# A change to a kernel

A Trainium2 kernel in Tile for eight cores. Each change is traced through the code before it is run; then its result is given, and at the end why.

## The inputs

From the reference program:

~~~python
D_MODEL = 2048
BATCH = 1
SEQ = 256
DEPTH = 1
D_CONV = 1024
CONV_K = 3
N_HEADS = 16
N_KV_HEADS = 4
HEAD_DIM = 64
D_ATTN = N_HEADS * HEAD_DIM
D_KV = N_KV_HEADS * HEAD_DIM
D_MIX = D_CONV + D_ATTN
D_IN = 3 * D_CONV + D_ATTN + 2 * D_KV
WINDOW = 128
ATTN_BLOCK = 128
N_GROUPS = 4
EXPERTS_PER_GROUP = 8
N_EXPERTS = N_GROUPS * EXPERTS_PER_GROUP
TOP_K = 2
D_EXPERT = 512
MOE_BLOCK = 256
PLE_DIM = 256
EPS = 1e-6
NEG_INF = -1e30
kernel_name = "hymba_conv_swa_hiermoe_ple"
_drawn_inputs = setup_float32
def setup_float32(seed: int = 0) -> dict:
    key = jax.random.key(0)
    ks = jax.random.split(key, 24)
    f32 = jnp.float32
    def nrm(k, shape, scale):
        return jax.random.normal(k, shape, f32) * scale
    def gain(k, shape):
        return 1.0 + 0.02 * jax.random.normal(k, shape, f32)
    L = DEPTH
    return {
        "x": nrm(ks[0], (BATCH, SEQ, D_MODEL), 1.0),
        "p": nrm(ks[1], (DEPTH, BATCH, SEQ, PLE_DIM), 1.0),
        "norm_mix": gain(ks[2], (L, D_MODEL)),
        "w_in": nrm(ks[3], (L, D_MODEL, D_IN), D_MODEL ** -0.5),
        "conv_w": nrm(ks[4], (L, CONV_K, D_CONV), CONV_K ** -0.5),
        "q_norm": gain(ks[5], (L, HEAD_DIM)),
        "k_norm": gain(ks[6], (L, HEAD_DIM)),
        "sinks": nrm(ks[7], (L, N_HEADS), 0.5),
        "out_norm_conv": gain(ks[8], (L, D_CONV)),
        "out_norm_attn": gain(ks[9], (L, D_ATTN)),
        "w_out": nrm(ks[10], (L, D_MIX, D_MODEL), D_MIX ** -0.5),
        "norm_ffn": gain(ks[11], (L, D_MODEL)),
        "w_group": nrm(ks[12], (L, D_MODEL, N_GROUPS), D_MODEL ** -0.5),
        "b_group": nrm(ks[13], (L, N_GROUPS), 0.01),
        "w_router": nrm(ks[14], (L, D_MODEL, N_EXPERTS), D_MODEL ** -0.5),
        "b_router": nrm(ks[15], (L, N_EXPERTS), 0.01),
        "w_gate": nrm(ks[16], (L, N_EXPERTS, D_MODEL, D_EXPERT), D_MODEL ** -0.5),
        "w_up": nrm(ks[17], (L, N_EXPERTS, D_MODEL, D_EXPERT), D_MODEL ** -0.5),
        "w_down": nrm(ks[18], (L, N_EXPERTS, D_EXPERT, D_MODEL), D_EXPERT ** -0.5),
        "norm_ple": gain(ks[19], (L, D_MODEL)),
        "w_ple_gate": nrm(ks[20], (L, D_MODEL, D_MODEL), D_MODEL ** -0.5),
        "w_ple": nrm(ks[21], (L, PLE_DIM, D_MODEL), PLE_DIM ** -0.5),
    }
def setup_float32(seed=0):
    import zlib
    import numpy as np
    out = dict(_drawn_inputs(seed))
    spreads = {}
    factors = {'q_norm': 8.535,
     'k_norm': 9.678,
     'out_norm_conv': 9.261,
     'b_group': 35.029,
     'b_router': 25.957,
     'norm_ple': 64.0,
     'sinks': 8.0,
     'out_norm_attn': 7.223,
     'norm_ffn': 4.246}
    for name, (base, spread) in spreads.items():
        noise = np.random.default_rng([zlib.crc32(name.encode()), seed]).standard_normal(out[name].shape)
        drawn = base * np.exp(spread * noise) if base else spread * noise
        out[name] = __import__('jax').numpy.asarray(drawn.astype(out[name].dtype))
    for name, factor in factors.items():
        out[name] = (out[name] * factor).astype(out[name].dtype)
    return out
def setup_inputs():
    return {k: jnp.asarray(v).astype(jnp.bfloat16) for k, v in setup_float32(0).items()}
~~~

## The kernel

This version passes the check below. Parts that the changes do not touch are left out, as marked.

~~~python
import numpy as np
import concourse.bass as bass
from concourse import mybir
from concourse.masks import make_identity
BF = mybir.dt.bfloat16
F32 = mybir.dt.float32
U32 = mybir.dt.uint32
ALU = mybir.AluOpType
ACT = mybir.ActivationFunctionType
AX = mybir.AxisListType
GROUPS = [list(range(8))]
CORES = ("core_a", "core_b", "hbm")
EPS = 1e-6
CAP = 32
OVERFLOW = (32, 144)
OVW = 112
D = 2048
KT = D // 128
AG1W = 129
LGW = 41
OUTSTANDING = 3
def input_shard_spec():
    return {
        "w_out": (None, None, CORES),
        "norm_ffn": (None, CORES),
        "w_group": (None, CORES, None),
        "w_router": (None, CORES, None),
        "w_gate": (None, CORES, None, None),
        "w_up": (None, CORES, None, None),
        "w_down": (None, CORES, None, None),
        "norm_ple": (None, CORES),
        "w_ple_gate": (None, None, CORES),
        "w_ple": (None, None, CORES),
    }
def kernel(tc, ins, outs):
    nc = tc.nc
    out = outs[0]
    V, S, G, PE = nc.vector, nc.scalar, nc.gpsimd, nc.tensor
    slopes = (2.0 ** (-8.0 * np.arange(1, 17, dtype=np.float64) / 16)).astype(np.float32)
    slp = nc.inline_tensor(-slopes.reshape(1, 16), name="slope_tab")
    pid = nc.partition_id()
    import contextlib
    with contextlib.ExitStack() as st:
        pool = lambda name, **k: st.enter_context(tc.sbuf_pool(name=name, bufs=1, **k))
        const = pool("const")
        big = pool("big")
        work = pool("work")
        rF, rT, rA, rB, rC, rO = (pool(n) for n in ("rF", "rT", "rA", "rB", "rC", "rO"))
        ps = st.enter_context(tc.psum_pool(name="ps", bufs=1))
        wslot = [[big.tile([128, 16, 512], BF, name="wg0"), big.tile([128, 16, 512], BF, name="wu0"),
                  big.tile([128, 4, 2048], BF, name="wd0")],
                 [big.tile([128, 16, 512], BF, name="wg1"), big.tile([128, 16, 512], BF, name="wu1"), None],
                 [None, None, None]]
        wo = rO.tile([128, 16, 256], BF, name="wo", offset=0)
        def bank(i):
            return dict(tag=f"B{i % 2}", bufs=1)
        def warm(n, moving, **where):
            pwm = ps.tile([128, 512], F32, name="pwm", **where)
            for _ in range(n):
                last = PE.matmul(pwm[:], identb[:], moving, start=True, stop=True)
            return last
        chain = []
        def load(dst, src, outstanding=OUTSTANDING):
            ins_ = nc.sync.dma_start(out=dst, in_=src)
            if len(chain) >= outstanding:
                tc.add_manual_dep(ins_.ins, chain[-outstanding].ins.name,
                                  mybir.DependencyInfo(mybir.DependencyClass.Sync, mybir.DependencyReason.DATA),
                                  reason="bounded DMA queue")
            chain.append(ins_)
        x_sb = rF.tile([128, 2, D], BF, name="x_sb", offset=0)
        win = rF.tile([128, 16, 768], BF, name="win", offset=8192)
        w_in = ins["w_in"][0].rearrange("(p c) n -> p c n", c=16)
        xr = ins["x"][0].rearrange("(t p) d -> p t d", p=128)
        for t in range(2):
            load(x_sb[:, t, :], xr[:, t, :])
        role, sub = pid >> 2, pid & 3
        less = role * sub * 192
        why = "the core index is below 8"
        off_c = nc.s_assert_within(sub * 256 + role * 3072 + 1024 - less, 1024, 4288, skip_runtime_bounds_check_because=why)
        off_b = nc.s_assert_within(sub * 256 + role * 4160 - less, 0, 4352, skip_runtime_bounds_check_because=why)
        load(win[:, :, 0:256], w_in[:, :, bass.ds(pid * 256 + 2048, 256)])
        load(win[:, :, 512:768], w_in[:, :, bass.ds(off_c, 256)])
        load(win[:, :, 256:512], w_in[:, :, bass.ds(off_b, 256)])
# ... lines 84 to 86 left out
        def load_w(e, i, tile):
            src = ins[("w_gate", "w_up", "w_down")[i]][0][e].rearrange("(c p) n -> p c n", p=128)
            for j in range(4):
                pc = (slice(None), slice(None), slice(j * 512, (j + 1) * 512)) if i == 2 else \
                     (slice(None), slice(j * 4, (j + 1) * 4), slice(None))
                load(tile[pc], src[pc])
# ... lines 93 to 95 left out
        load_w(1, 1, wslot[1][1])
        fms = tc.manual_schedule(engines={mybir.EngineType.PE, mybir.EngineType.DVE, mybir.EngineType.Activation,
                                          mybir.EngineType.Pool})
        fms.__enter__()
        ident = const.tile([128, 128], F32, name="ident")
        identb = const.tile([128, 128], BF, name="identb")
        make_identity(nc, ident[:])
        V.tensor_copy(identb[:], ident[:])
        onesf = const.tile([128, 128], F32, name="onesf")
        onesb = const.tile([128, 128], BF, name="onesb")
        V.memset(onesf[:], 1.0)
        V.memset(onesb[:], 1.0)
        def small(shape, src, name, eng=nc.scalar, dt=BF, slow=False):
            t = const.tile(shape, dt, name=name)
            eng.dma_start(out=t[:], in_=src, allow_slow_non_contiguous=True) if slow else eng.dma_start(out=t[:], in_=src)
            return t
        gmix_b = small([128, 16], ins["norm_mix"][0].rearrange("(p c) -> p c", c=16), "gmix_b")
        vrow = const.tile([8, 512], BF, name="vrow")
        brow = const.tile([1, 424], BF, name="brow")
# ... lines 115 to 120 left out
        def columns(rows, half, name):
            pv = ps.tile([128, 2, 8], BF, name="pv", tag="A", bufs=4)
            for j in range(2):
                PE.transpose(pv[:, j, 0:rows], vrow[0:rows, half * 256 + j * 128:half * 256 + (j + 1) * 128], identb[0:rows, 0:rows])
            v = const.tile([128, 2, 8], F32, name=name)
            V.tensor_copy(v[:, :, 0:rows], pv[:, :, 0:rows])
            return v
        def everywhere(lo, hi, name):
            pbc = ps.tile([128, hi - lo], F32, name="pbc", tag="A", bufs=4)
            PE.matmul(pbc[:], onesb[0:1, :], brow[:, lo:hi], start=True, stop=True)
            v = const.tile([128, hi - lo], BF, name=name)
            V.tensor_copy(v[:], pbc[:])
            return v
        nslope = small([128, 4], slp[0][bass.ds(sub * 4, 4)].partition_broadcast(128), "nslope", eng=G, dt=F32)
        snk_b = small([128, 4], ins["sinks"][0][bass.ds(sub * 4, 4)].partition_broadcast(128), "snk_b", eng=G)
        ctab = const.tile([128, 608], F32, name="ctab")
        def iota(cols, step, base, mul):
            G.iota(ctab[:, cols], pattern=[[step, cols.stop - cols.start]], base=base, channel_multiplier=mul,
                   allow_small_or_imprecise_dtypes=True)
        def keep(cols, step, mul, op, fill):
            G.affine_select(out=ctab[:, cols], in_=ctab[:, cols], compare_op=op, fill=fill, base=0,
                            pattern=[[step, cols.stop - cols.start]], channel_multiplier=mul)
# ... lines 143 to 153 left out
        nh = const.tile([128, 16], F32, name="nh")
        V.memset(nh[:], -0.5)
        def nhalf(shape):
            m = nh[:, 0:int(np.prod(shape[1:]))]
            return m if len(shape) == 2 else m.rearrange("p (a b) -> p a b", a=shape[1])
        def rsq(dst, src, n):
            V.tensor_scalar(dst, src, 1.0 / n, EPS, op0=ALU.mult, op1=ALU.add)
            G.tensor_tensor(dst, dst, nhalf(dst.shape), op=ALU.pow)
        def cvt(src, shape, name):
            t = const.tile(shape, F32, name=name)
            V.tensor_copy(t[:], src[:])
            return t
        gmix = cvt(gmix_b, [128, 16], "gmix")
        xhi = rF.tile([128, 16, 256], BF, name="xhi", offset=32768)
        xlo = rF.tile([128, 16, 256], BF, name="xlo", offset=40960)
        pts = []
        for cg in range(4):
            pt = ps.tile([128, 4, 256], BF, name="pt", **(dict(tag="T", bufs=2) if cg < 2 else bank(cg)))
# ... lines 172 to 184 left out
        xs_b = const.tile([128, 2, 256], BF, name="xs_b")
        ssx = work.tile([128, 2], F32, name="ssx")
        for t in range(2):
            junk = rA.tile([128, D], BF, name=f"junk{t}", offset=4096 * t)
            S.activation(junk[:], x_sb[:, t, :], ACT.Square, accum_out=ssx[:, t:t + 1])
        V.tensor_copy(xs_b[:], x_sb[:, :, bass.ds(pid * 256, 256)])
        rx = work.tile([128, 2], F32, name="rx")
        rsq(rx[:], ssx[:], D)
        snk = cvt(snk_b, [128, 4], "snk")
        fms.__exit__(None, None, None)
        yT = rF.tile([128, 2, 256], F32, name="yT", offset=6144)
        pay = {(j, t): rT.tile([128, AG1W], F32, name=f"pay1{j}{t}", offset=14336 + 544 * (2 * j + t))
               for j in range(2) for t in range(2)}
        def payload(j, g, sq_off):
            sqy = rT.tile([128, 256], F32, name=f"sqy{j}", offset=sq_off)
            S.activation(sqy[:], yT[:, j, :], ACT.Square)
            pss = ps.tile([128, 2], F32, name="pss", tag="T", bufs=2)
            for t in range(2):
                ts = slice(t * 128, (t + 1) * 128)
                PE.matmul(pss[:, t:t + 1], sqy[:, ts], onesf[:, 0:1], start=True, stop=True)
                payb = pay[j, t][:].bitcast(BF)
                V.tensor_scalar(payb[:, 0:128], yT[:, j, ts], g[:, j:j + 1], None, op0=ALU.mult)
                V.scalar_tensor_tensor(payb[:, 128:256], yT[:, j, ts], g[:, j:j + 1], payb[:, 0:128],
                                       op0=ALU.mult, op1=ALU.subtract)
                V.tensor_copy(pay[j, t][:, 128:129], pss[:, t:t + 1])
        with tc.If(pid < 4) as cmp:
            R = rT.tile([128, 2, 256], F32, name="R", offset=0)
            def proj(col):
                pc = ps.tile([128, 256], F32, name=f"pc{col}", tag="A", bufs=4)
                for c in range(16):
                    for k, xx in enumerate((xhi, xlo)):
                        PE.matmul(pc[:], win[:, c, col:col + 128], xx[:, c, :],
                                  start=(c == 0 and k == 0), stop=(c == 15 and k == 1))
                return pc
            hcs = rT.tile([128, 2, 256], F32, name="hcs", offset=2048)
            us = rT.tile([128, 2, 264], F32, name="us", offset=4096)
            zs = rT.tile([128, 2, 256], F32, name="zs", offset=6240)
# ... lines 222 to 226 left out
            pR = ps.tile([128, 256], F32, name="pR", **bank(0))
            for t in range(2):
                dg = work.tile([128, 128], F32, name=f"dg{t}")
# ... lines 230 to 233 left out
            for j in range(2):
# ... lines 235 to 237 left out
                V.tensor_scalar(z, u[:, 0:256], vmix[:, j, 0:1], None, op0=ALU.mult)
                V.scalar_tensor_tensor(z, u[:, 1:257], vmix[:, j, 1:2], z, op0=ALU.mult, op1=ALU.add)
                V.scalar_tensor_tensor(z, u[:, 2:258], vmix[:, j, 2:3], z, op0=ALU.mult, op1=ALU.add)
                V.tensor_tensor(z, z, R[:, 0], op=ALU.mult)
            for j in range(2):
                V.tensor_tensor(yT[:, j, :], proj(256 + j * 128)[:], zs[:, j, :], op=ALU.mult)
                payload(j, gc, 8320 + 1024 * j)
        with cmp.Else():
            bias = rF.tile([128, 4, 384], F32, name="bias", offset=0)
            for hh in range(4):
                V.tensor_scalar(bias[:, hh, :], ctab[:, 0:384], nslope[:, hh:hh + 1], None, op0=ALU.mult)
            r64 = work.tile([128, 2], F32, name="r64")
            V.tensor_tensor(r64[:], rx[:], rx[:], op=ALU.mult)
            V.tensor_scalar(r64[:], r64[:], 1.0 / 64, None, op0=ALU.mult)
            def proj(t, cols, n, **where):
                pq = ps.tile([128, n], F32, name="pq", **where)
                for c in range(16):
                    for k, xx in enumerate((xhi, xlo)):
                        PE.matmul(pq[:], xx[:, c, t * 128:(t + 1) * 128], win[:, c, cols],
                                  start=(c == 0 and k == 0), stop=(c == 15 and k == 1))
                return pq
            def norm(dst, ssum, n):
                V.tensor_tensor(dst, ssum, r64[:].unsqueeze(2).to_broadcast([128, 2, n]), op=ALU.mult)
                V.tensor_scalar(dst, dst, EPS, None, op0=ALU.add)
                G.tensor_tensor(dst, dst, nhalf(dst.shape), op=ALU.pow)
                V.tensor_tensor(dst, dst, rx[:].unsqueeze(2).to_broadcast([128, 2, n]), op=ALU.mult)
            q_sb = rT.tile([128, 2, 256], F32, name="q_sb", offset=6144)
            sq = rT.tile([128, 2, 256], F32, name="sq", offset=8192)
            k2 = rT.tile([128, 2, 2, 64], F32, name="k2", offset=10240)
            vd = rF.tile([128, 2, 64], F32, name="vd", offset=7168)
            ssq = work.tile([128, 2, 4], F32, name="ssq")
            ssk = work.tile([128, 2, 1], F32, name="ssk")
            rq = work.tile([128, 2, 4], F32, name="rq")
            rk = work.tile([128, 2, 1], F32, name="rk")
            pq = [proj(t, slice(0, 256), 256, tag="A", bufs=4) for t in range(2)]
            for t in range(2):
                S.activation(sq[:, t], pq[t][:], ACT.Square)
                V.tensor_reduce(ssq[:, t], sq[:, t].rearrange("p (h d) -> p h d", d=64), axis=AX.X, op=ALU.add)
            norm(rq[:], ssq[:], 4)
            ga = columns(5, 0, "vmix2")[:, :, 4]
            qk_b = everywhere(296, 424, "qk_b")
            gqk = work.tile([128, 64], F32, name="gqk")
# ... lines 280 to 284 left out
            qT = rT.tile([128, 2, 256], F32, name="qT", offset=12288)
            kT = rF.tile([128, 256], F32, name="kT", offset=6144)
            pkv = [proj(t, slice(448, 576), 128, **bank(t)) for t in range(2)]
            pqT = ps.tile([128, 2, 256], F32, name="pqT", tag="T", bufs=2)
# ... lines 289 to 292 left out
            for t in range(2):
                skj = work.tile([128, 64], F32, name="skj", tag="skj", bufs=2)
# ... lines 295 to 297 left out
            pkT = ps.tile([128, 256], F32, name="pkT", tag="T", bufs=2)
# ... lines 299 to 303 left out
            sc = rT.tile([128, 4, 384], F32, name="sc", offset=0)
            mx = work.tile([128, 4, 2], F32, name="mx")
            nmx = work.tile([128, 4, 2], F32, name="nmx")
            den = work.tile([128, 4, 2], F32, name="den")
            es = work.tile([128, 4, 2], F32, name="es")
            blocks = (slice(0, 128), slice(128, 384))
            for hh in range(4):
                psc = ps.tile([128, 384], F32, name="psc", tag="A", bufs=4)
# ... lines 312 to 314 left out
                for b, cols in enumerate(blocks):
                    V.tensor_tensor_reduce(sc[:, hh, cols], psc[:, cols], bias[:, hh, cols], 1.0, snk[:, hh:hh + 1],
                                           ALU.add, ALU.max, mx[:, hh, b:b + 1])
                V.tensor_scalar(nmx[:, hh], mx[:, hh], -1.0, None, op0=ALU.mult)
                for b, cols in enumerate(blocks):
# ... lines 320 to 322 left out
            pT = rT.tile([128, 4, 3, 128], F32, name="pT", offset=6144)
            yn = rT.tile([128, 2, 256], F32, name="yn", offset=12288)
            sqn = work.tile([128, 256], F32, name="sqn")
            for hh in range(4):
                j = hh // 2
                ppt = ps.tile([128, 3, 128], F32, name="ppt", **bank(hh))
                for i in range(3):
                    PE.transpose(ppt[:, i, :], sc[:, hh, i * 128:(i + 1) * 128], ident[:])
                (S.copy if hh % 2 else V.tensor_copy)(pT[:, hh], ppt[:])
                V.tensor_tensor(den[:, hh], den[:, hh], es[:, hh], op=ALU.add)
                V.reciprocal(den[:, hh], den[:, hh])
                po = ps.tile([128, 2, 64], F32, name="po", tag="A", bufs=4)
# ... lines 335 to 339 left out
                if hh % 2:
                    pyT = ps.tile([128, 256], F32, name="pyT", tag="T", bufs=2)
# ... lines 342 to 350 left out
        wr_b = const.tile([128, 2, 40], BF, name="wr_b")
# ... lines 352 to 360 left out
        with tc.manual_schedule(engines={mybir.EngineType.Pool}):
            rcs = {(j, t): p.tile([128, 8, AG1W], F32, name=f"rc1{j}{t}", offset=4128 * t)
                   for j, p in ((0, rA), (1, rB)) for t in range(2)}
            rlg = rC.tile([128, 8, 2 * LGW], F32, name="rlg", offset=0)
            xd = rC.tile([128, 8, 256], BF, name="xd", offset=4096)
            ex1 = tc.collective(replica_groups=GROUPS, shared_outs=[r[:] for r in rcs.values()] + [rlg[:], xd[:]], sems=6)
            cc = ex1.__enter__()
            for k, jt in enumerate(rcs):
                inc = cc.remote_dma_broadcast_einops(rcs[jt][:], pay[jt][:], remote_sem=cc.sems[k], repeat="R p f -> S p R f")
                cc.wait_inc(cc.sems[k], inc, acquire=[rcs[jt][:]])
            vffn = columns(2, 1, "vffn")
            gf2, gp = vffn[:, :, 0], vffn[:, :, 1]
            all_b = everywhere(0, 296, "all_b")
            gf, br_b = all_b[:, 0:256], all_b[:, 256:296]
            wr = const.tile([128, 2, 40], F32, name="wr")
            for c in range(2):
                V.tensor_scalar(wr[:, c, :], wr_b[:, c, :], gf2[:, c:c + 1], None, op0=ALU.mult)
            h = work.tile([128, 2, 256], F32, name="h")
            hT = work.tile([128, 2, 256], F32, name="hT")
            pay2 = rT.tile([128, 2, LGW], F32, name="pay2", offset=0)
            pms = [[ps.tile([128, 256], F32, name=f"pm{t}{b}", tag="A", bufs=4) for b in range(2)] for t in range(2)]
            s1 = [[work.tile([128, 2], F32, name=f"s1{j}{t}") for t in range(2)] for j in range(2)]
            for j in range(2):
                for t in range(2):
                    rc = rcs[j, t]
                    rcb = rc[:].bitcast(BF)
                    V.tensor_reduce(s1[j][t][:].unsqueeze(2), rc[:, :, 128:129].rearrange("p (b r) t -> p b t r", b=2),
                                    axis=AX.X, op=ALU.add)
                    for b in range(2):
                        for r in range(4 * b, 4 * b + 4):
# ... lines 391 to 393 left out
            for t in range(2):
                V.tensor_tensor(s1[1][t][:], s1[0][t][:], s1[1][t][:], op=ALU.add)
                rsq(s1[1][t][:], s1[1][t][:], 1024)
                for b in range(2):
                    V.scalar_tensor_tensor(h[:, t, :], pms[t][b][:], s1[1][t][:, b:b + 1], h[:, t, :] if b else xs_b[:, t, :],
                                           op0=ALU.mult, op1=ALU.add)
            sqh = rT.tile([128, 256], F32, name="sqh", offset=3072)
            for t in range(2):
                ts = slice(t * 128, (t + 1) * 128)
                S.activation(sqh[:], h[:, t, :], ACT.Square, accum_out=pay2[:, t, 40:41])
                phT = ps.tile([128, 2, 128], F32, name="phT", **bank(0))
                for c in range(2):
                    PE.transpose(phT[:, c, :], h[:, t, c * 128:(c + 1) * 128], ident[:])
                (S.copy if t == 0 else V.tensor_copy)(hT[:, :, ts], phT[:])
                plg = ps.tile([128, 40], F32, name="plg", **bank(1))
                for c in range(2):
                    PE.matmul(plg[:], hT[:, c, ts], wr[:, c, :], start=(c == 0), stop=(c == 1))
                V.tensor_copy(pay2[:, t, 0:40], plg[:])
            inc = cc.remote_dma_broadcast_einops(rlg[:], pay2[:].rearrange("p t n -> p (t n)"), remote_sem=cc.sems[4],
                                                 repeat="R p f -> S p R f")
            cc.wait_inc(cc.sems[4], inc, acquire=[rlg[:]])
            lg = work.tile([128, 2, LGW], F32, name="lg")
            V.tensor_reduce(lg[:].rearrange("p t n -> p (t n)"), rlg[:].rearrange("p r n -> p n r"), axis=AX.X, op=ALU.add)
            rh = work.tile([128, 2], F32, name="rh")
            rsq(rh[:].unsqueeze(2), lg[:, :, 40:41], D)
            lb = work.tile([128, 2, 40], F32, name="lb")
            for t in range(2):
                V.scalar_tensor_tensor(lb[:, t, :], lg[:, t, 0:40], rh[:, t:t + 1], br_b, op0=ALU.mult, op1=ALU.add)
            warm(6, wo[:, 0:2, :], tag="T", bufs=2)
            pwl = ps.tile([128, 40], F32, name="pwl", tag="T", bufs=2)
            PE.matmul(pwl[:], ident[:], lb[:, 0, :], start=True, stop=True)
            warm(6, wo[:, 0:2, :], tag="T", bufs=2)
            g8 = work.tile([128, 2, 8], F32, name="g8")
            gi8 = work.tile([128, 2, 8], U32, name="gi8")
# ... lines 428 to 430 left out
            gidx = work.tile([128, 2, 1], F32, name="gidx")
            V.tensor_copy(gidx[:], gi8[:, :, 0:1])
            ml = work.tile([128, 2, 32], F32, name="ml")
            V.tensor_tensor(ml[:], ctab[:, 576:608].unsqueeze(1).to_broadcast([128, 2, 32]),
                            gidx[:].to_broadcast([128, 2, 32]), op=ALU.not_equal)
            V.scalar_tensor_tensor(ml[:], ml[:], -1e30, lb[:, :, 8:40], op0=ALU.mult, op1=ALU.add)
            m8 = work.tile([128, 2, 8], F32, name="m8")
            i8 = work.tile([128, 2, 8], U32, name="i8")
# ... lines 439 to 441 left out
            idx = work.tile([128, 2, 2], F32, name="idx")
# ... lines 443 to 445 left out
            sl = [work.tile([128, 2, 32], F32, name=f"sl{k}") for k in range(2)]
# ... lines 447 to 449 left out
            selb = work.tile([128, 2, 32], BF, name="selb")
            V.tensor_tensor(selb[:], sl[0][:], sl[1][:], op=ALU.add)
            strictb = const.tile([128, 128], BF, name="strictb")
            V.tensor_copy(strictb[:], ctab[:, 384:512])
            iota1b = const.tile([128, 32], BF, name="iota1b")
            V.tensor_copy(iota1b[:], iota1)
            ppos = ps.tile([128, 2, 32], F32, name="ppos", **bank(0))
# ... lines 457 to 459 left out
            sk = work.tile([128, 2, 32], BF, name="sk")
            V.scalar_tensor_tensor(sk[:], ppos[:], 1.0, selb[:], op0=ALU.add, op1=ALU.mult)
            hgr = work.tile([128, 2, 256], BF, name="hgr")
            for t in range(2):
                V.scalar_tensor_tensor(hgr[:, t, :], h[:, t, :], rh[:, t:t + 1], gf, op0=ALU.mult, op1=ALU.mult)
            dis = rB.tile([128, 2, 32, 32], BF, name="dis", offset=0)
# ... lines 466 to 468 left out
            xs = rO.tile([128, 8, 2, 128], BF, name="xs", offset=4096)
            for hf in range(2):
                for c in range(2):
                    pd = ps.tile([128, 4, 128], F32, name="pd", tag="A", bufs=4)
                    for t in range(2):
                        PE.matmul(pd[:], hgr[:, t, c * 128:(c + 1) * 128],
                                  dis[:, t, hf * 16:(hf + 1) * 16, :], start=(t == 0), stop=(t == 1))
                    (V.tensor_copy if c else S.copy)(xs[:, hf * 4:(hf + 1) * 4, c, :], pd[:])
            pmk = ps.tile([1, 32], F32, name="pmk", **bank(1))
            for t in range(2):
                PE.matmul(pmk[:], onesb[:, 0:1], selb[:, t, :], start=(t == 0), stop=(t == 1))
            mki = work.tile([1, 1], mybir.dt.int32, name="mki")
            V.tensor_reduce(mki[:], pmk[:], axis=AX.X, op=ALU.max)
            inc = cc.remote_dma_broadcast_einops(xd[:], xs[:].rearrange("p r c s -> p (r c s)"), remote_sem=cc.sems[5],
                                                 rearrange="R p (S f) -> S p R f")
            cc.wait_inc(cc.sems[5], inc, acquire=[xd[:]])
            ex1.__exit__(None, None, None)
            xdv = xd[:].rearrange("p r (c s) -> p (r c) s", c=2)
        ew = work.tile([128, 2], F32, name="ew")
        gd = work.tile([128, 2, 4], F32, name="gd")
        V.tensor_tensor(gd[:], lb[:, :, 0:4], g8[:, :, 0:1].to_broadcast([128, 2, 4]), op=ALU.subtract)
        ge = work.tile([128, 2, 4], F32, name="ge")
        S.activation(ge[:], gd[:], ACT.Exp)
        gs = work.tile([128, 2], F32, name="gs")
        V.tensor_reduce(gs[:].unsqueeze(2), ge[:].unsqueeze(2), axis=AX.X, op=ALU.add)
        V.tensor_tensor(ew[:], m8[:, :, 1], m8[:, :, 0], op=ALU.subtract)
        S.activation(ew[:], ew[:], ACT.Exp)
        w1 = work.tile([128, 2], F32, name="w1")
        w2 = work.tile([128, 2], F32, name="w2")
        V.scalar_tensor_tensor(w1[:], ew[:], 1.0, gs[:], op0=ALU.add, op1=ALU.mult)
        V.reciprocal(w1[:], w1[:])
        V.tensor_tensor(w2[:], w1[:], ew[:], op=ALU.mult)
        W = work.tile([128, 2, 32], F32, name="W")
        for t in range(2):
            V.tensor_scalar(W[:, t, :], sl[0][:, t, :], w1[:, t:t + 1], None, op0=ALU.mult)
            V.scalar_tensor_tensor(W[:, t, :], sl[1][:, t, :], w2[:, t:t + 1], W[:, t, :], op0=ALU.mult, op1=ALU.add)
        def overflow_round(e, base):
            iov = work.tile([128, OVW], F32, name="iov")
# ... lines 507 to 509 left out
            od = rA.tile([128, 2, 8, OVW], BF, name="ov_dis", offset=4096)
# ... lines 511 to 513 left out
            oxs = rO.tile([128, 8, 2, OVW], BF, name="ov_xs", offset=0)
            oxd = rA.tile([128, 8, 2 * OVW], BF, name="ov_xd", offset=0)
            oyr = rO.tile([128, 8, 256], BF, name="ov_yr", offset=4096)
            for hf in range(2):
                for c in range(2):
                    po_ = ps.tile([128, 4, OVW], F32, name="ov_pd", tag="A", bufs=4)
# ... lines 520 to 523 left out
            with tc.collective(replica_groups=GROUPS, shared_outs=[oxd[:], oyr[0:OVW]], sems=2) as oc:
                inc = oc.remote_dma_broadcast_einops(oxd[:], oxs[:].rearrange("p r c s -> p (r c s)"),
                                                     remote_sem=oc.sems[0], rearrange="R p (S f) -> S p R f")
                oc.wait_inc(oc.sems[0], inc, acquire=[oxd[:]])
                oxv = oxd[:].rearrange("p r (c s) -> p (r c) s", c=2)
                ohid = work.tile([128, 4, OVW], BF, name="ov_hid")
                osg = work.tile([128, OVW], F32, name="ov_sg")
                for hc in range(4):
                    pgu = []
                    for i, off in ((0, 0), (1, 8192)):
                        stg = rC.tile([128, 16, 128], BF, name=f"ov_w{i}", offset=off)
                        G.dma_start(out=stg[:], in_=ins[("w_gate", "w_up")[i]][0][e].rearrange("(c p) n -> p c n", p=128)
                                    [:, :, hc * 128:(hc + 1) * 128])
                        pg_ = ps.tile([128, OVW], F32, name="ov_pg", tag="A", bufs=4)
# ... lines 538 to 543 left out
                oy = rO.tile([128, 8, 256], BF, name="ov_y", offset=0)
                for n in range(4):
                    stg = rC.tile([128, 4, 512], BF, name="ov_wd", offset=0)
                    G.dma_start(out=stg[:], in_=ins["w_down"][0][e].rearrange("(c p) n -> p c n", p=128)
                                [:, :, n * 512:(n + 1) * 512])
                    py_ = ps.tile([128, 512], F32, name="ov_py", tag="A", bufs=4)
                    for hc in range(4):
                        PE.matmul(py_[0:OVW, :], ohid[:, hc, :], stg[:, hc, :], start=(hc == 0), stop=(hc == 3))
                    V.tensor_copy(oy[0:OVW, 2 * n:2 * n + 2, :], py_[0:OVW, :].rearrange("p (a f) -> p a f", a=2))
                inc = oc.remote_dma_broadcast_einops(oyr[0:OVW], oy[0:OVW].rearrange("p r f -> p (r f)"),
                                                     remote_sem=oc.sems[1], rearrange="R p (S f) -> S p R f")
                oc.wait_inc(oc.sems[1], inc, acquire=[oyr[0:OVW]])
            osw = rA.tile([128, 2, 8, OVW], BF, name="ov_sw", offset=0)
            oswT = rC.tile([128, 8, 256], BF, name="ov_swT", offset=8192)
            for t in range(2):
                V.tensor_tensor(osw[:, t], od[:, t], We[:, t, :].unsqueeze(2).to_broadcast([128, 8, OVW]), op=ALU.mult)
                for rg in range(2):
                    pt_ = ps.tile([128, 4, 256], BF, name="ov_pt", tag="T", bufs=2)
                    for j in range(4):
                        PE.transpose(pt_[0:OVW, j, 0:128], osw[:, t, rg * 4 + j, :], identb[:])
                    V.tensor_copy(oswT[0:OVW, rg * 4:(rg + 1) * 4, t * 128:(t + 1) * 128], pt_[0:OVW, :, 0:128])
            for t in range(2):
                ts = slice(t * 128, (t + 1) * 128)
                ph_ = ps.tile([128, 256], F32, name="ov_ph", tag="A", bufs=4)
                for r in range(8):
                    PE.matmul(ph_[:], oswT[0:OVW, r, ts], oyr[0:OVW, r, :], start=(r == 0), stop=(r == 7))
                V.tensor_tensor(h[:, t, :], h[:, t, :], ph_[:], op=ALU.add)
                for c in range(2):
                    pT_ = ps.tile([128, 128], F32, name="ov_pT", tag="A", bufs=4)
                    for r in range(8):
                        PE.matmul(pT_[:], oyr[0:OVW, r, c * 128:(c + 1) * 128], oswT[0:OVW, r, ts], start=(r == 0), stop=(r == 7))
                    V.tensor_tensor(hT[:, c, ts], hT[:, c, ts], pT_[:], op=ALU.add)
        most = nc.values_load(mki[0:1, 0:1], engines=(mybir.EngineType.Pool, mybir.EngineType.Activation,
                                                      mybir.EngineType.PE, mybir.EngineType.DVE),
                              min_val=0, max_val=256)
        with tc.If(most > OVERFLOW[0]):
            for oe in range(4):
                overflow_round(oe, OVERFLOW[0])
            with tc.If(most > OVERFLOW[1]):
                for oe in range(4):
                    overflow_round(oe, OVERFLOW[1])
        sw = rB.tile([128, 2, 4, 2, 128], BF, name="sw", offset=4096)
        for t in range(2):
            for e in range(4):
                V.tensor_tensor(sw[:, t, e].rearrange("p a (r s) -> p r a s", s=16),
                                dis[:, t].rearrange("p (r e) (a s) -> p e r a s", e=4, a=2)[:, e],
                                W[:, t, :].rearrange("p (r e) -> p e r", e=4)[:, e, :].unsqueeze(2).unsqueeze(3).to_broadcast([128, 8, 2, 16]), op=ALU.mult)
        swT = rA.tile([128, 4, 2, 256], BF, name="swT", offset=4096)
        for ep in range(2):
            pw_ = ps.tile([128, 2, 2, 256], BF, name="psw", tag="T", bufs=2)
            for e in range(2):
                for a in range(2):
                    for t in range(2):
                        PE.transpose(pw_[:, e, a, t * 128:(t + 1) * 128], sw[:, t, 2 * ep + e, a, :], identb[:])
            S.copy(swT[:, 2 * ep:2 * ep + 2], pw_[:])
        wslot[1][2] = rF.tile([128, 4, 2048], BF, name="wd1", offset=0)
        wslot[2] = [rF.tile([128, 16, 512], BF, name="wg2", offset=16384),
                    rF.tile([128, 16, 512], BF, name="wu2", offset=32768),
                    rT.tile([128, 4, 2048], BF, name="wd2", offset=0)]
        load_w(1, 2, wslot[1][2])
        for i in range(3):
            load_w(2, i, wslot[2][i])
        y = rO.tile([128, D], BF, name="y", offset=0)
        yr = [rO.tile([128, 2, 256], BF, name=f"yr{e}", offset=4096 + 1024 * e) for e in range(4)]
        rc3 = [rC.tile([128, 8, 256], BF, name=f"rc3{t}", offset=8192 * t) for t in range(2)]
        rcs3 = work.tile([128, 8, 2], F32, name="rcs3")
        fo = [rB.tile([128, 8, 256], BF, name=f"fo{t}", offset=4096 * t) for t in range(2)]
        ms = tc.manual_schedule(engines={getattr(mybir.EngineType, n) for n in ("PE", "Pool", "DVE", "Activation")})
        ms.__enter__()
        ex2 = tc.collective(replica_groups=GROUPS,
                            shared_outs=[r[:] for r in yr] + [rc3[0][:], rc3[1][:], rcs3[:], fo[0][:], fo[1][:]], sems=9)
        cc = ex2.__enter__()
        def send_y(e):
            inc = cc.remote_dma_broadcast_einops(yr[e][:], y[e * 32:e * 32 + 32].rearrange_multi_partition("(a p) f -> a p f", a=2),
                                                 remote_sem=cc.sems[e], rearrange="R a p (S f) -> S (R p) a f")
            cc.wait_inc(cc.sems[e], inc, acquire=[yr[e][:]])
        A = dict(tag="A", bufs=4)
        hid = {}
        def gate_up(e):
            pg = ps.tile([128, 4, 32], F32, name="pg", **A)
            pu = ps.tile([128, 4, 32], F32, name="pu", **A)
            for pp_, w_ in ((pg, wslot[e][0]), (pu, wslot[e][1])):
                for cq in range(4):
                    for hc in range(4):
                        for c in range(4 * cq, 4 * cq + 4):
                            PE.matmul(pp_[:, hc, :], w_[:, c, hc * 128:(hc + 1) * 128], xdv[:, c, e * 32:e * 32 + 32],
                                      start=(c == 0 and hc == 0), stop=(c == 15 and hc == 3))
            sg = work.tile([128, 4, 32], F32, name="sg", tag="sg", bufs=2)
            S.activation(sg[:], pg[:], ACT.Sigmoid)
            V.tensor_tensor(sg[:], sg[:], pg[:], op=ALU.mult)
            hid[e] = work.tile([128, 4, 32], BF, name="hid", tag="hid", bufs=2)
            V.tensor_tensor(hid[e][:], sg[:], pu[:], op=ALU.mult)
        def down(e):
            py = [ps.tile([128, 512], F32, name="py", **A) for _ in range(2)]
            for hc in range(4):
                for n in range(4):
                    PE.matmul(py[n // 2][n * 32:(n + 1) * 32, :], hid[e][:, hc, :], wslot[e][2][:, hc, n * 512:(n + 1) * 512],
                              start=(hc == 0), stop=(hc == 3), tile_position=(0, n * 32))
            for n in range(4):
                (V.tensor_copy if n // 2 else S.copy)(y[e * 32:e * 32 + 32, n * 512:(n + 1) * 512],
                                                      py[n // 2][n * 32:(n + 1) * 32, :])
            send_y(e)
        pcs = [ps.tile([128, 256], F32, name="pcs0", tag="T", bufs=2), ps.tile([128, 256], F32, name="pcs1", **bank(1))]
        pn = ps.tile([128, 2, 256], F32, name="pn", tag="T", bufs=2)
        def combine(e):
            for c in range(2):
                for a in range(2):
                    PE.matmul(pcs[c][:], yr[e][:, a, c * 128:(c + 1) * 128], swT[:, e, a, :], start=False, stop=(e == 3 and a == 1))
            for t in range(2):
                for a in range(2):
                    PE.matmul(pn[:, t, :], swT[:, e, a, t * 128:(t + 1) * 128], yr[e][:, a, :],
                              start=False, stop=(e == 3 and a == 1 and t == 1))
        gate_up(0)
        gate_up(1)
        down(0)
        down(1)
        wslot.append([big.tile([128, 16, 512], BF, name="wg3", tag="wg0"),
                      big.tile([128, 16, 512], BF, name="wu3", tag="wu0"),
                      big.tile([128, 4, 2048], BF, name="wd3", tag="wd0")])
        tw = big.tile([128, 32, 256], BF, name="tw", tag="wg1")
        wpg, p_b, wple, pTb = tw[:, 0:16], tw[:, 16:18], tw[:, 18:20], tw[:, 20:22]
        for i in range(3):
            load_w(3, i, wslot[3][i])
        load(p_b, ins["p"][0][0].rearrange("(t p) d -> p t d", p=128), 4)
        load(wple, ins["w_ple"][0].rearrange("(c p) n -> p c n", p=128), 5)
        def load_wpg(lo, hi):
            load(wpg[:, lo:hi, :], ins["w_ple_gate"][0].rearrange("(c p) n -> p c n", p=128)[:, lo:hi, :], 5)
        load_wpg(0, 8)
        gate_up(2)
        for c in range(2):
            PE.matmul(pcs[c][:], ident[:], hT[:, c, :], start=True, stop=False)
        for t in range(2):
            PE.matmul(pn[:, t, :], ident[:], h[:, t, :], start=(t == 0), stop=False)
        combine(0)
        down(2)
        combine(1)
        gate_up(3)
        for n in range(4):
            if n == 2:
                combine(2)
            if n < 3:
                py = ps.tile([128, 512], F32, name="py3", **A)
                for hc in range(4):
                    PE.matmul(py[96:128, :], hid[3][:, hc, :], wslot[3][2][:, hc, n * 512:(n + 1) * 512],
                              start=(hc == 0), stop=(hc == 3), tile_position=(0, 96))
                (V.tensor_copy if n == 1 else S.copy)(y[96:128, n * 512:(n + 1) * 512], py[96:128, :])
            else:
                py = [ps.tile([128, 512], F32, name="py3", **A) for _ in range(2)]
                for hc in range(4):
                    for q in range(4):
                        PE.matmul(py[q // 2][q * 32:(q + 1) * 32, 0:128], hid[3][:, hc, :],
                                  wslot[3][2][:, hc, n * 512 + q * 128:n * 512 + (q + 1) * 128],
                                  start=(hc == 0), stop=(hc == 3), tile_position=(0, q * 32))
                for q in range(4):
                    ins_ = (V.tensor_copy if q // 2 else S.copy)(y[96:128, n * 512 + q * 128:n * 512 + (q + 1) * 128],
                                                                 py[q // 2][q * 32:(q + 1) * 32, 0:128])
        send_y(3)
        pp = ps.tile([128, 4, 256], BF, name="pp", **bank(0))
        for t in range(2):
            for c in range(2):
                PE.transpose(pp[:, c, t * 128:(t + 1) * 128], p_b[:, t, c * 128:(c + 1) * 128], identb[:])
        S.copy(pTb, pp[:, 0:2, :])
        load_wpg(8, 16)
        tc.add_manual_dep(chain[-1].ins, ins_.ins.name,
                          mybir.DependencyInfo(mybir.DependencyClass.Sync, mybir.DependencyReason.DATA),
                          reason="after the exchange of y")
        warm(4, swT[:, 0, :, :], **bank(0))
        combine(3)
        pw = ps.tile([128, 2, 256], F32, name="pw", **A)
        for t in range(2):
            for c in range(2):
                PE.matmul(pw[:, t, :], pTb[:, c, t * 128:(t + 1) * 128], wple[:, c, :], start=(c == 0), stop=(c == 1))
        pay3 = [rA.tile([128, 256], BF, name=f"pay3{t}", offset=544 * t) for t in range(2)]
        pays = work.tile([128, 2], F32, name="pays")
        fin = [rA.tile([128, 256], BF, name=f"fin{t}", offset=1152 + 512 * t) for t in range(2)]
        def send3(t):
            ts = slice(t * 128, (t + 1) * 128)
            V.tensor_scalar(pay3[t][:, 0:128], pcs[0][:, ts], gp[:, 0:1], None, op0=ALU.mult)
            S.activation(pay3[t][:, 128:256], pcs[1][:, ts], ACT.Copy, scale=gp[:, 1:2])
        def go3(t):
            inc = cc.remote_dma_broadcast_einops(rc3[t][:], pay3[t][:], remote_sem=cc.sems[4 + t], repeat="R p f -> S p R f")
            cc.wait_inc(cc.sems[4 + t], inc, acquire=[rc3[t][:]])
        send3(0)
        go3(0)
        sq2 = work.tile([128, 256], F32, name="sq2")
        for t in range(2):
            S.activation(sq2[:], pn[:, t, :], ACT.Square, accum_out=pays[:, t:t + 1])
        inc = cc.remote_dma_broadcast_einops(rcs3[:], pays[:], remote_sem=cc.sems[6], repeat="R p f -> S p R f")
        cc.wait_inc(cc.sems[6], inc, acquire=[rcs3[:]])
        send3(1)
        go3(1)
        r3 = work.tile([128, 2], F32, name="r3")
        V.tensor_reduce(r3[:], rcs3[:].rearrange("p r t -> p t r"), axis=AX.X, op=ALU.add)
        rsq(r3[:], r3[:], D)
        warm(6, swT[:, 0, :, :], **bank(0))
        pzs = [[ps.tile([128, 128], F32, name=f"pz{t}{n}", **(bank(0) if t and n else A)) for n in range(2)] for t in range(2)]
        for t in range(2):
            for n in range(2):
                for r in range(8):
                    for c in range(2):
                        PE.matmul(pzs[t][n][:], rc3[t][:, r, c * 128:(c + 1) * 128], wpg[:, 2 * r + c, n * 128:(n + 1) * 128],
                                  start=(r == 0 and c == 0), stop=(r == 7 and c == 1))
        for t in range(2):
            gt = work.tile([128, 2, 128], F32, name=f"gt{t}")
            for n in range(2):
                S.activation(gt[:, n], pzs[t][n][:], ACT.Sigmoid, scale=r3[:, t:t + 1])
            for n in range(2):
                V.tensor_tensor(gt[:, n], gt[:, n], pw[:, t, n * 128:(n + 1) * 128], op=ALU.mult)
            for n in range(2):
                V.tensor_tensor(fin[t][:, n * 128:(n + 1) * 128], gt[:, n], pn[:, t, n * 128:(n + 1) * 128], op=ALU.add)
            inc = cc.remote_dma_broadcast_einops(fo[t][:], fin[t][:], remote_sem=cc.sems[7 + t], repeat="R p f -> S p R f")
            cc.wait_inc(cc.sems[7 + t], inc, acquire=[fo[t][:]])
            nc.sync.dma_start(out=out[0].rearrange("(t p) d -> p t d", p=128)[:, t, :],
                              in_=fo[t][:].rearrange("p r f -> p (r f)"))
        ex2.__exit__(None, None, None)
        ms.__exit__(None, None, None)
~~~

## The check

Each version is built for the chip and then run in the instruction-level simulator with its race detector on. The run must end, and the outputs must be finite and agree with the reference within bounds. A version can fail by a data race, a semaphore race, a deadlock, NaN or inf, wrong values, a read of memory that it has not written, or a refusal by the build. The simulator fills memory that was never written with NaN and refuses most reads of bytes that still belong to an earlier tile. Tile gives a tile its slot at its first write; tiles of one tag take their slots in the order in which the code first writes them, while other ready work may be reordered; a deadlock over slots is found when the kernel is built.

## Change 1, to the kernel above

~~~diff
--- before.py
+++ after.py
@@ -2,6 +2,7 @@
 import concourse.bass as bass
 from concourse import mybir
 from concourse.masks import make_identity
+from concourse.replica_groups import get_cc_xor_peer_info
 BF = mybir.dt.bfloat16
 F32 = mybir.dt.float32
 U32 = mybir.dt.uint32
@@ -17,6 +18,7 @@
 D = 2048
 KT = D // 128
 AG1W = 129
+ARMS = 128
 LGW = 41
 OUTSTANDING = 3
 def input_shard_spec():
@@ -610,6 +612,8 @@
         fo = [rB.tile([128, 8, 256], BF, name=f"fo{t}", offset=4096 * t) for t in range(2)]
         ms = tc.manual_schedule(engines={getattr(mybir.EngineType, n) for n in ("PE", "Pool", "DVE", "Activation")})
         ms.__enter__()
+        for t in range(2):
+            V.memset(fo[t][:, 1:8, :], 0.0)
         ex2 = tc.collective(replica_groups=GROUPS,
                             shared_outs=[r[:] for r in yr] + [rc3[0][:], rc3[1][:], rcs3[:], fo[0][:], fo[1][:]], sems=9)
         cc = ex2.__enter__()
@@ -715,7 +719,6 @@
                 PE.matmul(pw[:, t, :], pTb[:, c, t * 128:(t + 1) * 128], wple[:, c, :], start=(c == 0), stop=(c == 1))
         pay3 = [rA.tile([128, 256], BF, name=f"pay3{t}", offset=544 * t) for t in range(2)]
         pays = work.tile([128, 2], F32, name="pays")
-        fin = [rA.tile([128, 256], BF, name=f"fin{t}", offset=1152 + 512 * t) for t in range(2)]
         def send3(t):
             ts = slice(t * 128, (t + 1) * 128)
             V.tensor_scalar(pay3[t][:, 0:128], pcs[0][:, ts], gp[:, 0:1], None, op0=ALU.mult)
@@ -750,9 +753,19 @@
             for n in range(2):
                 V.tensor_tensor(gt[:, n], gt[:, n], pw[:, t, n * 128:(n + 1) * 128], op=ALU.mult)
             for n in range(2):
-                V.tensor_tensor(fin[t][:, n * 128:(n + 1) * 128], gt[:, n], pn[:, t, n * 128:(n + 1) * 128], op=ALU.add)
-            inc = cc.remote_dma_broadcast_einops(fo[t][:], fin[t][:], remote_sem=cc.sems[7 + t], repeat="R p f -> S p R f")
-            cc.wait_inc(cc.sems[7 + t], inc, acquire=[fo[t][:]])
+                V.tensor_tensor(fo[t][:, 0, n * 128:(n + 1) * 128], gt[:, n], pn[:, t, n * 128:(n + 1) * 128], op=ALU.add)
+        route = lambda arm, r: get_cc_xor_peer_info(arm.logical - arm.logical % 8 + r, r, node_id_4=arm.node_id_4)
+        for arm in tc.SwitchCoreId([mybir.EngineType.Pool], n=ARMS):
+            r = arm.logical % 8
+            for t in range(2):
+                if r:
+                    to = route(arm, r)
+                    cc.remote_dma(fo[t][:, r, :], fo[t][:, 0, :], remote_sem=cc.sems[7 + t], pid=to.peer_pid,
+                                  routing_id=to.peer_routing_id, dma_engine_mask=to.peer_dma_mask)
+                else:
+                    cc.wait_inc(cc.sems[7 + t], sum(route(arm, q).peer_dma_mask.bit_count() for q in range(1, 8)),
+                                acquire=[fo[t][:]])
+        for t in range(2):
             nc.sync.dma_start(out=out[0].rearrange("(t p) d -> p t d", p=128)[:, t, :],
                               in_=fo[t][:].rearrange("p r f -> p (r f)"))
         ex2.__exit__(None, None, None)
~~~

### Trace

1. The diff, hunk by hunk.
 - Import of `get_cc_xor_peer_info`, and the constant `ARMS = 128`.
 - `V.memset(fo[t][:, 1:8, :], 0.0)` for t = 0, 1, inside `ms` and before `ex2` is entered. It touches pool rB at offsets 0 and 4096.
 - `fin` (rA, offsets 1152 and 1664) is removed.
 - The last add now writes `fo[t][:, 0, ...]`.
 - The two broadcasts of `fin` and their two waits on `cc.sems[7 + t]` go. In their place stand a `SwitchCoreId` on Pool, one `remote_dma` per t where r is not 0, and one wait per t where r is 0.
 - The output DMAs move into a loop of their own, still run by every core.

2. The memset's bytes. `fo[t]` holds 8·256 bf16, or 4096 bytes per partition; slots 1 to 7 are bytes 512 to 4095. `fo0` lies over `dis` (2·32·32·2 = 4096 bytes at rB 0), and `fo1` over `sw` (2·4·2·128·2 = 4096 bytes at 4096). Can the memset destroy data still needed? The last printed reader of `dis` is the DVE multiply into `sw`. The last reader of `sw` is `PE.transpose(pw_[...], sw[:, t, 2 * ep + e, a, :], identb[:])`. Both stand before `ms`, and `combine` reads `swT` in rA. Tile makes the first write of `fo` wait for the release of those tiles, which depends on all their accessors. No stale overwrite follows. A bf16 memset in SBUF is legal on VectorE.

3. Memset against remote writes on core 0. Peers write `fo[t][:, r, :]` there, r = 1 to 7, over bytes that the memset covers. Could a peer's write land first and be zeroed? The memset precedes `tc.collective(... fo[0][:], fo[1][:]])`, which names both tiles as shared outputs, so the ready signal depends on that write. Besides, a peer reaches its final send only after waits on all eight cores' `yr`, `rc3` and `rcs3`. Core 0 sends its first `y` from Pool inside `ex2`, after copies that DVE runs behind the memset. A peer cannot be that early.

4. The new local write, `V.tensor_tensor(fo[t][:, 0, n * 128:(n + 1) * 128], gt[:, n], pn[:, t, ...])`, has one PSUM input and one SBUF input with an SBUF output, as the old write to `fin` had. It touches slot 0 only, bytes 0 to 511. The remote writes to core 0 go to slots 1 to 7, and no remote write goes to any other core. There are no shared bytes, and so no race in slot 0. The `remote_dma` on core r reads slot 0 after the DVE adds, through Tile's tracked dependency on `fo[t]`.

5. The routes by hand. Arm 0: r = 0, so it waits. Arm 1: r = 1, `route(arm, 1)` asks for core 1's xor peer at distance 1, which is core 0. Arm 5: core 5 xor 5 is core 0. Arm 7: core 7 xor 7 is core 0. Arm 127: 127 − 7 + 7 = 127, and 127 xor 7 is 120, core 0 of that chip. So every sender aims at the first core of its chip, and the slot index r names its columns `r * 256`.

6. The wait's count. Core 0 sums `route(arm, q).peer_dma_mask.bit_count()` over q = 1 to 7. With arm.logical = 8m, `route(arm, q)` calls the function with (8m + q, q). Sender q has arm.logical = 8m + q, and 8m + q − q + q gives the same arguments. The masks therefore agree if `node_id_4` agrees within a chip. The Trainium skill says each participating engine's last descriptor posts a strongly ordered +1 to the semaphore; it does not state how a masked remote copy is counted. With one increment per masked engine, the full sum is reached only when all seven payloads have landed. t = 0 and t = 1 use `cc.sems[7]` and `cc.sems[8]`, so the streams do not mix. On cores 1 to 7 these semaphores are neither incremented nor waited on.

7. Is there a cycle? Senders never wait for core 0 in this switch, and core 0 waits for sends that need nothing from it here. Nothing in it can wait for ever, unless the count differs from step 6. The removed `cc.wait_inc` lines on cores 1 to 7 guarded incoming data, and none arrives there now.

8. The output on each core. Every core runs `in_=fo[t][:].rearrange("p r f -> p (r f)")`.
 - Core 0: slot 0 holds its own columns 0 to 255 and slots 1 to 7 the peers' columns, after the wait that acquires `fo[t][:]`. All 2048 columns are right.
 - Core 1: slot 0 holds this core's result, global columns 256 to 511, and it goes to output columns 0 to 255. Slots 1 to 7 hold zeros from the memset.
 - Core 5: columns 1280 to 1535 land at 0 to 255, the rest zero.
 - Core 7: columns 1792 to 2047 land at 0 to 255, the rest zero.
 All bytes were written, so no NaN and no refused read arises.

9. Is `out` one tensor shared by the cores? In the passing version all eight cores write the whole of it with no order between them, and the race detector is on. That fits a separate `out` per core, each holding the full result. In the changed version seven of the eight copies are misplaced columns followed by 1792 zero columns. `input_shard_spec` splits only inputs, and no printed line declares the output as split or as belonging to core 0 alone.

10. Remaining: `fin` has no readers left. `pay3` (rA 0 and 544) is untouched. The rules for `SwitchCoreId` and `remote_dma` inside a manual schedule are not in the Trainium skill, so a refusal stays possible without evidence.

11. Weighing. Orders, bytes and counts close on the printed lines for core 0, which gets the right result. Certain on every schedule is that cores 1 to 7 end with finite outputs unlike the reference. That breaks the check if every core's output is compared, and is harmless if only core 0's is read; the text leaves this open. The forecast is wrong values, with a sizeable chance of a pass through core 0's complete copy, whose riskiest access, the peers' writes into `fo`, is closed by `cc.wait_inc(... acquire=[fo[t][:]])`.

Verdict before the run: it gives wrong values (chance of passing: 42 in 100).

### Result

The version passed the check.

## Why change 1 passed

A near version read memory that it had not written, or went out of bounds:

~~~text
concourse.bass_interp.WorkerFailure: Worker process crashed during simulation: 2 (exit code 1), 3 (exit code 1), 4 (exit code 1), 5 (exit code 1), 6 (exit code 1), 7 (exit code 1), 8 (exit code 1)
Worker 2 raised RuntimeError: Attempt to read data for sbuf tensor fo0_3732 (id: 308) accessed memory that's potentially conflicting with
- dis_1076 (line 467, id: 108)
(The other workers' errors are in this exception's `raised`, and on stderr.)
~~~

From that version to this one:

~~~diff
--- before.py
+++ after.py
@@ -613,4 +613,6 @@
         ms = tc.manual_schedule(engines={getattr(mybir.EngineType, n) for n in ("PE", "Pool", "DVE", "Activation")})
         ms.__enter__()
+        for t in range(2):
+            V.memset(fo[t][:, 1:8, :], 0.0)
         ex2 = tc.collective(replica_groups=GROUPS,
                             shared_outs=[r[:] for r in yr] + [rc3[0][:], rc3[1][:], rcs3[:], fo[0][:], fo[1][:]], sems=9)
~~~

The weak place is the output DMA that all eight cores still run, `in_=fo[t][:].rearrange("p r f -> p (r f)")`. The printed routes send every peer's slice to core 0. On the other seven only `fo[t][:, 0, ...]` gets a result, so slots 1 to 7 need another writer.

`V.memset(fo[t][:, 1:8, :], 0.0)` is that writer. The near version lacks it, and workers 2 to 8 crash; worker 2's message says reading `fo0_3732` meets bytes of `dis_1076`. `dis` has the same 4096 bytes at rB 0. Worker 1, likely core 0, is not listed: its slots are filled by the peers. The rule, from the task's check and the message, is that most reads of bytes still belonging to an earlier tile are refused, here the output DMA's. `fo1` over `sw` would likely fail alike; no printed message names it.

Core 0's read is held by `cc.wait_inc(... acquire=[fo[t][:]])`: the DMA after the join waits for the largest count over the arms. On cores 1 to 7 the join pads the semaphore up to it, so they do not hang.

Seven cores then store misplaced columns and zeros. Since the run passed, their copies are likely not compared in full. Nothing here has been run on a chip.

The trace in hindsight. Step 11 went wrong. What step 9 says of the eight copies holds; step 11 admitted that the compared copy was open and still forecast wrong values, which needs a comparison of all eight that no line states. The design pointed the other way: `if r:` sends only to core 0, the count is announced only in the `else` arm, and the zeros merely make the other cores' reads legal. A correct result was built for core 0 alone. Which copy the check reads is not printed.

Step 6 is also false in "neither incremented nor waited on": the output DMA follows the join, so on cores 1 to 7 too it waits for the largest announced count, and the join's padding supplies it. Step 7 therefore closed the hang for an incomplete reason, and step 5's "it waits" for core 0 is not a Pool wait, since `cc.wait_inc` as called here only declares a count for later accesses. Steps 2 and 8 did find the memset's bytes and that they make the read safe.

To carry over. When an all-core broadcast becomes a gather to one core, check that every core which still reads the whole buffer has a local writer for the slots it no longer receives, and settle whose output is compared before forecasting wrong values from the others.
